# A change to a kernel

A Trainium2 kernel in raw Bass. Each change is traced through the code before it is run; then its result is given, and at the end why.

## The inputs

From the reference program:

~~~python
D_MODEL = 1024
BATCH = 1
SEQ = 512
DEPTH = 2
GRID_W = 64
CTX_LEN = 256
N_Q_HEADS = 8
N_KV_HEADS = 2
GROUP = N_Q_HEADS // N_KV_HEADS
HEAD_DIM = 64
ATTN_WIDTH = N_Q_HEADS * HEAD_DIM
KV_WIDTH = N_KV_HEADS * HEAD_DIM
CONV_WIDTH = D_MODEL - ATTN_WIDTH
IN_WIDTH = ATTN_WIDTH + 2 * KV_WIDTH + 2 * CONV_WIDTH
CONV_KERNEL = 31
CONV_PAD = CONV_KERNEL // 2
WINDOW = 128
BLOCK_Q = 128
SPAN = BLOCK_Q + 2 * WINDOW
D_FF = -(-8 * D_MODEL // (3 * 256)) * 256
ROPE_BASE = 10000.0
ROPE_HALF = HEAD_DIM // 2
ROPE_FREQS = HEAD_DIM // 4
EPS = 1e-6
NEG_INF = -1e30
SCALE = HEAD_DIM ** -0.5
kernel_name = "hybrid_swa_conformer_dit"
_drawn_inputs = setup_inputs
def setup_inputs(seed: int = 0) -> dict:
    key = jax.random.key(seed)
    ks = jax.random.split(key, 20)
    f32 = jnp.float32
    nrm = lambda k, shape, s: jax.random.normal(k, shape, f32) * s
    return {
        "x": nrm(ks[0], (BATCH, SEQ, D_MODEL), 1.0),
        "c": nrm(ks[1], (BATCH, D_MODEL), 1.0),
        "ctx": nrm(ks[2], (BATCH, CTX_LEN, D_MODEL), 1.0),
        "c_ctx": nrm(ks[3], (D_MODEL,), 1.0),
        "w_ada": nrm(ks[4], (DEPTH, D_MODEL, 6 * D_MODEL), D_MODEL ** -0.5),
        "b_ada": nrm(ks[5], (DEPTH, 6 * D_MODEL), 0.02),
        "g_mix": 1.0 + nrm(ks[6], (DEPTH, D_MODEL), 0.05),
        "w_in": nrm(ks[7], (DEPTH, D_MODEL, IN_WIDTH), D_MODEL ** -0.5),
        "attn_sink": nrm(ks[8], (DEPTH, N_Q_HEADS), 1.0),
        "w_dw": nrm(ks[9], (DEPTH, CONV_KERNEL, CONV_WIDTH), CONV_KERNEL ** -0.5),
        "b_dw": nrm(ks[10], (DEPTH, CONV_WIDTH), 0.02),
        "ln_g": 1.0 + nrm(ks[11], (DEPTH, CONV_WIDTH), 0.05),
        "ln_b": nrm(ks[12], (DEPTH, CONV_WIDTH), 0.02),
        "g_attn_out": 1.0 + nrm(ks[13], (DEPTH, ATTN_WIDTH), 0.05),
        "g_conv_out": 1.0 + nrm(ks[14], (DEPTH, CONV_WIDTH), 0.05),
        "w_out": nrm(ks[15], (DEPTH, D_MODEL, D_MODEL), D_MODEL ** -0.5),
        "g_ffn": 1.0 + nrm(ks[16], (DEPTH, D_MODEL), 0.05),
        "w_gate_up": nrm(ks[17], (DEPTH, D_MODEL, 2 * D_FF), D_MODEL ** -0.5),
        "w_down": nrm(ks[18], (DEPTH, D_FF, D_MODEL), D_FF ** -0.5),
        "g_final": 1.0 + nrm(ks[19], (D_MODEL,), 0.05),
    }
def setup_inputs(seed=0):
    import zlib
    import numpy as np
    out = dict(_drawn_inputs(seed))
    spreads = {}
    factors = {'attn_sink': 8.0, 'b_dw': 3.931, 'ln_b': 5.275}
    for name, (base, spread) in spreads.items():
        noise = np.random.default_rng([zlib.crc32(name.encode()), seed]).standard_normal(out[name].shape)
        drawn = base * np.exp(spread * noise) if base else spread * noise
        out[name] = __import__('jax').numpy.asarray(drawn.astype(out[name].dtype))
    for name, factor in factors.items():
        out[name] = (out[name] * factor).astype(out[name].dtype)
    return out
~~~

## The kernel

This version passes the check below. Parts that the changes do not touch are left out, as marked.

~~~python
import math
from contextlib import ExitStack
import numpy as np
import concourse.bass as bass
from concourse import mybir
F32, F32R, BF16 = mybir.dt.float32, mybir.dt.float32r, mybir.dt.bfloat16
ALU, ACT, AX = mybir.AluOpType, mybir.ActivationFunctionType, mybir.AxisListType
P = 128
D = 1024
DT = D // P
DEPTH = 2
N, L = 512, 256
T = N + L
TB, NB, LB = T // P, N // P, L // P
HEADS, KV, HD = 8, 2, 64
GRP = HEADS // KV
AW = HEADS * HD
CW = D - AW
CT = CW // P
TAPS = 31
PAD = TAPS // 2
HC = N + 2
HW = HC + L + 2
D_FF = 2816
FT = D_FF // P
CHUNKS = (8, 8, 6)
GRID_W, FREQS = 64, HD // 4
EPS = 1e-6
SCALE = HD ** -0.5
# ... lines 30 to 34 left out
ZW = PAD + N + PAD + L + PAD + 3
# ... lines 36 to 42 left out
    OFF[name_] = n_
    n_ += width_
# ... lines 45 to 51 stand in the diff
FIRST, USES = {}, {}
n_ = m_ = 0
# ... lines 54 to 69 left out
def queries(layer):
    return [(g, b, [t for tiles in KEY_TILES[b] for t in tiles]) for g in range(KV)
            for b in range(TB if layer == 0 else NB)]
class Chain:
    def __init__(self, engine, sem):
        self.engine, self.sem, self.n = engine, sem, 0
    def link(self, instruction):
        instruction.then_inc(self.sem, 1)
        self.n += 1
        self.engine.wait_ge(self.sem, self.n)
def hybrid_backbone(nc, xT, params, w_ada, w_conv, w_mix, w_out, w_gu, w_dn0, w_dn1, w_dn2,
                    rope, ident_in, masks_in, out):
    with ExitStack() as ctx:
        def sb(name, shape, dt=F32):
            return ctx.enter_context(nc.sbuf_tensor(name, shape, dt))
        def sem(name):
            return ctx.enter_context(nc.semaphore(name))
# ... lines 87 to 93 left out
        ssum = sb("ssum", [P, T])
        sq = [sb(f"sq{j}", [P, T]) for j in range(2)]
        tmp = [sb(f"tmp{j}", [P, T]) for j in range(2)]
        act_out = sb("act_out", [P, T])
        ada_row = act_out[:, 0:AGW // 4]
        rs = sb("inv_root", [P, T])
        shifted = sb("shift_product", [P, 2, 2])
        shifted_rot = sb("shift_product_rotated", [P, 2])
        scratch = sb("diagonals", [P, T])
# ... lines 103 to 116 left out
        nmax = sb("neg_max", [P, 4])
        nsink = sb("nsink", [P, DEPTH, HEADS])
# ... lines 119 to 124 stand in the diff
            with ExitStack() as s:
                z = s.enter_context(nc.sbuf_tensor("z_padded", [P, CT, ZW], F32))
# ... lines 127 to 132 stand in the diff
                zr = [s.enter_context(nc.sbuf_tensor(f"z_shifted{j}", [P, SH, RW], F32)) for j in range(2)]
            with ExitStack() as s:
                ada_first = [s.enter_context(nc.sbuf_tensor(f"ada_first{j}", [P, AGW], F32)) for j in range(DT - 1)]
            with ExitStack() as s:
                s.enter_context(nc.sbuf_tensor("gap_conv", [P, CT * (ZW + T)], F32))
                ada_in_u = s.enter_context(nc.sbuf_tensor("ada_in_u", [P, AGW], F32))
            with ExitStack() as s:
                s.enter_context(nc.sbuf_tensor("gap_ff", [P, 2 * max(CHUNKS) * T], F32))
# ... lines 141 to 144 left out
        with ExitStack() as s:
            prob = s.enter_context(nc.sbuf_tensor("prob", [P, 3, 5 * P], F32))
            V = s.enter_context(nc.sbuf_tensor("v_tokens", [P, TB, KV * HD], F32))
            s.enter_context(nc.sbuf_tensor("gap", [P, CT * HW - 5 * P * 3 - TB * KV * HD], F32))
            aT = s.enter_context(nc.sbuf_tensor("attn_out", [P, CT, T], F32))
            s.enter_context(nc.sbuf_tensor("gap2", [P, CT * (HW - T)], F32))
            PT = s.enter_context(nc.sbuf_tensor("probT", [P, 2, 5, GRP, P], F32))
# ... lines 152 to 158 stand in the diff
        par_in, x_in, const_in, mask_in = sem("par_in"), sem("x_in"), sem("const_in"), sem("mask_in")
        raw_in = [sem(f"raw_in{j}") for j in range(2)]
        ada_in = [sem(f"ada_in{j}") for j in range(2)]
        first_in = [sem(f"ada_first_in{j}") for j in range(DT)]
        wd_in = [sem(f"w_conv_in{j}") for j in range(2)]
        zr_in = [sem(f"z_shifted_in{j}") for j in range(2)]
        y_out = sem("out_stored")
        w_high, w_low = sem("w_high_ready"), sem("w_low_ready")
        gemm = sem("gemm_tile_done")
        slot_free = [sem(f"slot_read_out{j}") for j in range(2)]
# ... lines 169 to 171 left out
        sum_ok, tok_mm, tok_root = sem("feature_sum_ready"), sem("token_mean_done"), sem("token_root_done")
        diag_ok, bc_ok = sem("diagonal_ready"), sem("stat_broadcast_done")
        sq_ok, sq_used = sem("square_ready"), sem("square_added")
        high_ok, h_ok, rs_ok = sem("h_high_ready"), sem("h_tile_ready"), sem("inv_root_ready")
        sh_high, sh_ok, sh_out = sem("shift_high_ready"), sem("shift_ready"), sem("gated_tile_ready")
        x_added, gate_ok, z_ok, ff_ok = sem("x_tile_added"), sem("gate_ready"), sem("z_ready"), sem("ff_product_ready")
        conv_mm, conv_ok, zpad = sem("conv_sums_done"), sem("conv_tile_copied"), sem("z_padding_zero")
        r_ok, qk_high, qk_ok = sem("rope_done"), sem("qk_high_ready"), sem("qk_ready")
        v_ok, v_tr, v_ready = sem("v_copied"), sem("v_transposed"), sem("v_ready")
        s_ok, max_ok, exp_ok, prob_ok = sem("scores_done"), sem("max_ready"), sem("exp_ready"), sem("prob_ready")
        row_ok, sink_ok, recip_ok = sem("row_max_ready"), sem("sink_added"), sem("inv_sum_ready")
# ... lines 183 to 188 stand in the diff
        def col(name, i, layer=0):
            o = (layer * LAYER_COLS if name not in ("g_final", "cond") else 0) + OFF[name] + i
            return par[:, o:o + 1]
        def streams(context):
            return [(0, N, 0)] + ([(N, T, 1)] if context else [])
# ... lines 194 to 197 left out
        def tok_cols(context, of_h):
            return [(0, 0, N)] + ([(1, *((HC, HC + L) if of_h else (N, T)))] if context else [])
        def product(slot, context):
            if context:
                return wide[:, 1024 * slot:1024 * slot + T], lambda ap: ap[:, 0:T]
            return bank[:, 2 * slot:2 * slot + 2, 0:N // 2], lambda ap: ap[:, 0:N].rearrange("p (h n) -> p h n", h=2)
        def gains(layer, which, context, k):
# ... lines 205 to 222 stand in the diff
        group_index = {g: i for i, g in enumerate(groups)}
        ADA_IN = {(0, "u"): 1, (0, "qkv"): 2, (0, "dn0"): 3, (0, "dn1"): 4, (0, "dn2"): 5}
# ... lines 225 to 240 left out
                ADA_PLACES[g, k] = (tile, ada_in[place], 16 * uses[place], last_use[place])
                last_use[place] = g * DT + k + 1
# ... lines 243 to 251 stand in the diff
            sp.dma_start(par[:], params).then_inc(par_in, 16)
            def load_ada(unit):
                tile, landed, _, free = ADA_PLACES[unit]
# ... lines 255 to 300 left out
        def _(pe):
            mm = nc.tensor.matmul
            def ada_unit(unit):
                k = unit[1]
                tile, landed, count, _ = ADA_PLACES[unit]
# ... lines 306 to 310 left out
            def ada_turn(g):
                pe.wait_ge(ada_rowed, g + 1)
# ... lines 313 to 331 stand in the diff
                    last = mm(bank[:, BC + 1, 0:L], ones[:], con, start=True, stop=True)
                last.then_inc(bc_ok, 1)
            def tile_product(w, k0_w, slot, ktiles, rhsH, rhsL, k0_rhs, cols, ready=None, after=()):
                for k in range(ktiles):
                    if ready is not None:
                        pe.wait_ge(ready[0], ready[1] + k + 1)
                    for n, (weights, rhs) in enumerate(((wH, rhsH), (wH, rhsL), (wL, rhsH))):
                        for bk, a, b in cols:
                            last = mm(bank[:, 2 * slot + bk, 0:b - a], weights[w][:, k0_w + k, :],
                                      rhs[:, k0_rhs + k, a:b], start=(k == 0 and n == 0),
                                      stop=(k == ktiles - 1 and n == 2))
                    if k == ktiles - 1:
                        last.then_inc(gemm, 1)
                    for at, issue in after:
                        if at == k:
                            issue()
# ... lines 348 to 367 left out
            def phase(layer, name, ktiles, rhsH, rhsL, cols, ready=None, key=None, blocks=TB):
# ... lines 369 to 384 left out
                            conv_tile(layer, CONV_AFTER[name, 2 * i + j])
                if loop:
# ... lines 387 to 405 stand in the diff
                def scores(n):
                    q, i = order[n]
                    g, b, keys = qs[q]
                    u = unit0 + n
                    if n == 0:
# ... lines 411 to 417 stand in the diff
                    parts, at = [], first
                    for tiles in KEY_TILES[b]:
# ... lines 420 to 442 left out
                def values(q, m):
                    g, b, keys = qs[q]
# ... lines 445 to 450 stand in the diff
                        last = mm(bank[HD * odd:HD * odd + HD, BC + n % 2, 0:2 * P], V[:, keys[m], HD * g:HD * g + HD],
                                  PT[:, n % 2, m, 2 * odd:2 * odd + 2, :].rearrange("p h q -> p (h q)"),
# ... lines 453 to 458 left out
                for b in range(TB):
                    last = nc.tensor.transpose(wide[:, 512 * PTB + P * b:512 * PTB + P * b + P],
                                               tmp[1][:, P * b:P * b + P], ident[:])
# ... lines 462 to 467 stand in the diff
                        scores(n + 4)
# ... lines 469 to 484 left out
            for layer in range(DEPTH):
# ... lines 486 to 490 left out
                for i in range(PAIRS_OF["qkv"]):
                    for j in range(2):
                        turn = i + j == 0 and (layer, "qkv") in TURN_IN
                        keys_or_values = 2 * i + j in (0, 5)
                        gemm_block(layer, "qkv", i, j, DT, hH, hL, mod_cols(context or keys_or_values),
                                   after=[(DT - 1, lambda: ada_turn(TURN_IN[layer, "qkv"]))] if turn else ())
                        for u in ada_units(layer, "qkv", 2 * i + j):
# ... lines 498 to 508 stand in the diff
                          (layer, "n2") if c == 0 else None, blocks)
                    phase(layer, f"dn{c}", tiles, aH, aL, tok_cols(context, False), (ff_low, layer * FT + sum(CHUNKS[:c])))
# ... lines 511 to 513 left out
        def _(act):
            f = nc.scalar.activation
            def split_high(layer, name, i, j):
                step = 4 if name in ("oa", "ob") else 2
                done = 2 * USES[layer, name] + (2 * j + 2 if step == 4 else j + 1)
                act.wait_ge(gemm, i * step + done)
                act.wait_ge(raw_in[j], i * 16 + 16 * (FIRST[layer, name] + 2))
                k = ktiles_after(layer, name, i)
                f(wH[j][:, 0:k, :], raw[j][:, 0:k, :], ACT.Copy).then_inc(w_high, 1)
# ... lines 523 to 526 left out
            def square(series, layer, k, src):
                n = sq_index[layer, series] + k
                if n >= 2:
                    act.wait_ge(sq_used, n - 1)
                w = src.shape[-1]
                f(sq[n % 2][:, 0:w], src, ACT.Square).then_inc(sq_ok, 1)
            def root(key, blocks):
                act.wait_ge(tok_mm, root_index[key] + 1)
                f(per_tok[:, 0, 0:blocks], bank[:, SMALL, 0:blocks], ACT.Sqrt, bias=eps[:]).then_inc(tok_root, 1)
            def copy_root(key, width):
                act.wait_ge(bc_ok, stat_index[key] + 1)
                f(rs[:, 0:width], wide[:, 512 * BC:512 * BC + width], ACT.Copy).then_inc(rs_ok, 1)
            def high(k, src, scales):
                for a, b, scale in scales:
                    last = f(hH[:, k, hcols(a, b)], src[:, a:b], ACT.Copy, scale=scale)
                last.then_inc(high_ok, 1)
            def shift_high(layer, shift):
                for at in (N, HW - 2):
                    last = f(hH[:, :, at:at + 2], mod[:, layer, shift * DT:(shift + 1) * DT, :], ACT.Copy)
                last.then_inc(sh_high, 1)
            def ada_rows(g):
# ... lines 548 to 550 left out
                f(ada_row, bank[:, ADA, :], ACT.Copy).then_inc(ada_rowed, 1)
# ... lines 552 to 554 left out
            def conv_copy(layer, k, width):
# ... lines 556 to 562 stand in the diff
                def exponential(n):
# ... lines 564 to 570 left out
                    f(esink[:, c:c + 1], col("sink", qs[q][0] * GRP + i, layer), ACT.Exp,
                      bias=nmax[:, c:c + 1]).then_inc(exp_ok, 1)
                def prob_turned(n):
# ... lines 574 to 579 left out
                    f(PT[:, group % 2, 0:w, i % 2 * 2 + i // 2, :],
                      wide[:, 512 * PTB:512 * PTB + P * w].rearrange("p (k q) -> p k q", k=w), ACT.Copy).then_inc(pt_ok, 1)
                act.wait_ge(v_tr, layer + 1)
                f(V[:], wide[:, 512 * PTB:512 * PTB + T].rearrange("p (t c) -> p t c", t=TB), ACT.Copy).then_inc(v_ready, 1)
                for n in range(-3, len(order)):
                    if n >= 0:
# ... lines 586 to 591 stand in the diff
              ACT.Silu).then_inc(cond_ok, 1)
# ... lines 593 to 598 left out
            f(maskb[:].rearrange("p m t -> p (m t)"), act_out[:, 0:2 * P], ACT.Copy).then_inc(casts_ok, 1)
# ... lines 600 to 608 left out
            for layer in range(DEPTH):
# ... lines 610 to 629 left out
                for i in range(3):
                    for j in range(2):
# ... lines 632 to 644 left out
                        else:
                            act.wait_ge(slot_free[1], USES[layer, "qkv"] + 3)
# ... lines 647 to 692 stand in the diff
                for c, tiles in enumerate(CHUNKS):
                    gu, dn = f"gu{c}", f"dn{c}"
                    ff = layer * FT + sum(CHUNKS[:c])
                    def gu_pair(i):
                        split_high(layer, gu, i, 0)
                        act.wait_ge(slot_free[0], i + (USES[layer, gu] + 1))
# ... lines 699 to 735 left out
        def _(dve):
            chain = Chain(dve, dve_self)
            tt, stt, ts = nc.vector.tensor_tensor, nc.vector.scalar_tensor_tensor, nc.vector.tensor_scalar
            def f32(ap):
                return ap.bitcast(F32)
            def split_low(layer, name, i, j):
                dve.wait_ge(w_high, i * 2 + (2 * FIRST[layer, name] + j + 3))
                k = ktiles_after(layer, name, i)
                tt(wL[j][:, 0:k, :], raw[j][:, 0:k, :], f32(wH[j][:, 0:k, :]), ALU.subtract).then_inc(w_low, 1)
            def add_square(series, layer, k, width):
                n = sq_index[layer, series] + k
                dve.wait_ge(sq_ok, n + 1)
                if k:
                    dve.wait_ge(sq_used, n)
                    tt(ssum[:, 0:width], ssum[:, 0:width], sq[n % 2][:, 0:width], ALU.add).then_inc(sq_used, 1)
                else:
                    nc.vector.tensor_copy(ssum[:, 0:width], sq[n % 2][:, 0:width]).then_inc(sq_used, 1)
            def sum_done(series, layer, tiles):
                dve.wait_ge(sq_used, sq_index[layer, series] + tiles)
                nc.vector.tensor_copy(mx[:, 0:1], ssum[:, 0:1]).then_inc(sum_ok, 1)
            def diagonal(key, blocks):
                n = root_index[key] + 1
                dve.wait_ge(tok_root, n)
                chain.link(nc.vector.reciprocal(per_tok[:, 1, 0:blocks], per_tok[:, 0, 0:blocks]))
                for b in range(blocks):
                    last = ts(diag[:, b, :], ident[:], per_tok[:, 1, b:b + 1], None, ALU.mult)
                last.then_inc(diag_ok, 1)
            def low(n, k, src, scales):
                dve.wait_ge(high_ok, n + 1)
                for a, b, scale in scales:
                    last = stt(out=hL[:, k, hcols(a, b)], in0=src[:, a:b], scalar=scale,
                               in1=f32(hH[:, k, hcols(a, b)]), op0=ALU.mult, op1=ALU.subtract)
                last.then_inc(h_ok, 1)
            def shift_low(layer, shift):
                dve.wait_ge(sh_high, 2 * layer + (1 if shift == 0 else 2))
                for at in (N, HW - 2):
                    last = tt(hL[:, :, at:at + 2], mod[:, layer, shift * DT:(shift + 1) * DT, :],
                              f32(hH[:, :, at:at + 2]), ALU.subtract)
                last.then_inc(sh_ok, 1)
# ... lines 775 to 799 left out
            def update(layer, slot, use, gate, t, context):
                dve.wait_ge(slot_free[slot], use)
                for a, b, v in streams(context):
                    xt = x[:, t, a:b]
                    last = stt(out=xt, in0=bank[:, 2 * slot + (a >= N), 0:b - a],
# ... lines 805 to 811 stand in the diff
                for a, b, v in streams(context):
# ... lines 813 to 819 stand in the diff
                def row_max(n):
# ... lines 821 to 850 left out
                for n in range(-3, len(order)):
# ... lines 852 to 857 left out
                    if n + 4 < len(order):
# ... lines 859 to 871 stand in the diff
                scale_product(j, split)
                split_low(layer, "qkv", t // 2, j)
                dve.wait_ge(slot_free[j], USES[layer, "qkv"] + t // 2 + 1)
# ... lines 875 to 899 left out
            for layer in range(DEPTH):
# ... lines 901 to 925 left out
                for i in range(3):
                    for j in range(2):
# ... lines 928 to 943 left out
                        else:
                            dve.wait_ge(gemm, 2 * USES[layer, "qkv"] + t + 1)
                            dve.wait_ge(qk_ok, 5 * layer + 4)
                            scale_product(1, True)
# ... lines 948 to 1014 stand in the diff
                    gu, dn = f"gu{c}", f"dn{c}"
                    ff = layer * FT + sum(CHUNKS[:c])
                    def gu_pair(i):
                        dve.wait_ge(gemm, i * 2 + (2 * USES[layer, gu] + 1))
                        scale_product(0, context)
                        split_low(layer, gu, i, 0)
                        dve.wait_ge(gemm, i * 2 + (2 * USES[layer, gu] + 2))
# ... lines 1022 to 1071 left out
        def _(pool):
# ... lines 1073 to 1096 left out
            for layer in range(DEPTH):
# ... lines 1098 to 1104 left out
                if layer:
                    pool.wait_ge(ada_mm, DT * (ADA_IN[0, "qkv"] + 1))
                for k in range(2):
                    load_conv(layer, k)
                for k in range(CT):
# ... lines 1110 to 1121 stand in the diff
    return KTILES[min(p, PAIRS - 1)] if isinstance(i, int) else KTILES[FIRST[layer, name]]
def weight_blocks(w, outs, k_tiles):
    blocks = np.stack([np.concatenate([w[:, P * k:P * k + P, o:o + P] for k in ks], axis=2)
# ... lines 1125 to 1147 left out
    return rope, np.eye(P, dtype=np.float32), masks
# ... lines 1149 to 1161 left out
    q_k_v, half = AW + 2 * KV * HD, AW + 2 * KV * HD + CW
# ... lines 1163 to 1188 left out
~~~

## The check

Each version is built for the chip and then run in the instruction-level simulator with its race detector on. The run must end, and the outputs must be finite and agree with the reference within bounds. A version can fail by a data race, a semaphore race, a deadlock, NaN or inf, wrong values, a read of memory that it has not written, or a refusal by the build. The simulator fills memory that was never written with NaN and refuses most reads of bytes that still belong to an earlier tile. The race detector takes semaphore waits and drains, with what follows from them, as order. Queue order serves between TensorE's matmuls and transposes, except in the row-tile case below; on another engine it does not order a compute instruction's write after an earlier compute instruction's read, whatever the distance. It also counts as data races, when nothing orders them, two engines on one PSUM bank and 32-partition quadrant, reads included; two matmuls from different row tiles of one tiling mode into one bank and quadrant; and two Pool instructions in which different Q7 cores both read or both write the same 16 partitions, the cores being counted from each operand's start partition. A wait on an engine's compute instruction covers its earlier compute instructions. Most reads of SBUF or PSUM bytes last written under another tensor's name are refused, padding included.

## Change 1, to the kernel above

~~~diff
--- before.py
+++ after.py
@@ -45,7 +45,7 @@
 LAYER_COLS = n_
 OFF["g_final"], OFF["cond"] = DEPTH * LAYER_COLS, DEPTH * LAYER_COLS + DT
 COLS = DEPTH * LAYER_COLS + DT + 2 * DT
-PHASES = [("u", 4, 8), ("qkv", 3, 8), ("oa", 2, 8), ("ob", 2, 8)]
+PHASES = [("u", 4, 8), ("qkv", 3, 8), ("ob", 2, 8), ("oa", 2, 8)]
 for c_, k_ in enumerate(CHUNKS):
     PHASES += [(f"gu{c_}", k_, 8), (f"dn{c_}", 4, k_)]
 PAIRS_OF = {name_: pairs_ for name_, pairs_, _ in PHASES}
@@ -119,6 +119,7 @@
         esink = sb("esink", [P, 4])
         psums = sb("psums", [P, 4])
         eps = sb("eps", [P, 1])
+        sum_mark = sb("sum_mark", [P, 1])
         with ExitStack() as h_scope:
             hH = h_scope.enter_context(nc.sbuf_tensor("h_high", [P, DT, HW], F32R))
             hL = h_scope.enter_context(nc.sbuf_tensor("h_low", [P, DT, HW], F32R))
@@ -127,6 +128,12 @@
                 cv = s.enter_context(nc.sbuf_tensor("conv", [P, CT, T], F32))
                 K2 = s.enter_context(nc.sbuf_tensor("k_stacked", [P, KV, 2, T], F32R))
                 Q2 = s.enter_context(nc.sbuf_tensor("q_stacked", [P, HEADS, T], F32R))
+            with ExitStack() as s:
+                conv_high = s.enter_context(nc.sbuf_tensor("conv_high", [P, CT, ZW], F32R))
+                conv_low = s.enter_context(nc.sbuf_tensor("conv_low", [P, CT, T], F32R))
+                s.enter_context(nc.sbuf_tensor("gap_k_stacked", [P, KV * 2 * T], F32))
+                attn_high = s.enter_context(nc.sbuf_tensor("attn_high", [P, CT, T], F32R))
+                attn_low = s.enter_context(nc.sbuf_tensor("attn_low", [P, CT, T], F32R))
             with ExitStack() as s:
                 s.enter_context(nc.sbuf_tensor("gap_z_conv", [P, CT * (ZW + T)], F32))
                 s.enter_context(nc.sbuf_tensor("gap_k", [P, KV * 2 * T + HEADS * T - 2 * SH * RW], F32))
@@ -152,7 +159,7 @@
         bank = ctx.enter_context(nc.psum_tensor("banks", [P, 8, 512], F32))
         wide = bank[:].rearrange("p b n -> p (b n)")
         ADA, SMALL, BC, PTB = 4, 5, 6, 4
-        probs = [prob[:, 0, :], prob[:, 1, :], prob[:, 2, :], sq[1][:, 0:5 * P]]
+        probs = [prob[:, 0, :], prob[:, 1, :], prob[:, 2, :], act_out[:, 0:5 * P]]
         def score_place(u, keys):
             at = 1024 * (u % 2) + (P if len(keys) == 5 else 0)
             return wide[:, at:at + P * len(keys)]
@@ -183,6 +190,8 @@
         pt_ps, pt_ok = sem("prob_transposed"), sem("probT_ready")
         pv_ok, a_ok = sem("pv_done"), sem("attn_group_ready")
         ln_d, ln_y, ln_s = sem("conv_centred"), sem("conv_scaled"), sem("conv_silu_done")
+        conv_sum, conv_hi, conv_lo = sem("conv_sum_ready"), sem("conv_high_ready"), sem("conv_low_ready")
+        an_ok = sem("attn_normalised")
         ff_high, ff_low = sem("ff_high_ready"), sem("ff_low_ready")
         y_ok = sem("out_tile_ready")
         dve_self, pool_self = sem("dve_self"), sem("pool_self")
@@ -205,18 +214,20 @@
             return [(a, b, gain[:, layer, which, k, v:v + 1]) for a, b, v in streams(context)]
         def shift_cols(slot):
             return bank[:, 2 * slot + 1, L:L + 2]
-        STATS = [(l, s) for l in range(DEPTH) for s in ("n1", "an", "mean", "var", "cn", "n2")] + [(DEPTH, "n1")]
+        STATS = [(l, s) for l in range(DEPTH) for s in ("n1", "mean", "var", "cn", "an", "n2")] + [(DEPTH, "n1")]
+        sum_index = {s: i for i, s in enumerate([s for s in STATS if s[1] in ("n1", "an", "n2")])}
+        conv_sum_index = {s: i for i, s in enumerate([s for s in STATS if s[1] in ("mean", "var", "cn")])}
         stat_index = {s: i for i, s in enumerate(STATS)}
         root_index = {s: i for i, s in enumerate([s for s in STATS if s[1] != "mean"])}
-        rs_index = {s: i for i, s in enumerate([s for s in STATS if s[1] not in ("mean", "var")])}
+        rs_index = {s: i for i, s in enumerate([s for s in STATS if s[1] not in ("mean", "an")])}
         h_index, n = {}, 0
         for s in STATS[:-1]:
-            if s[1] in ("n1", "an", "cn", "n2"):
+            if s[1] in ("n1", "an", "n2"):
                 h_index[s] = n
-                n += CT if s[1] in ("an", "cn") else DT
+                n += CT if s[1] == "an" else DT
         sq_index, n = {}, 0
         for l in range(DEPTH):
-            for s, tiles in [("x", DT)] * (l == 0) + [("an", CT), ("var", CT), ("cn", CT), ("ob", DT), ("dn2", DT)]:
+            for s, tiles in [("x", DT)] * (l == 0) + [("var", CT), ("cn", CT), ("an", CT), ("oa", DT), ("dn2", DT)]:
                 sq_index[l, s] = n
                 n += tiles
         groups = [(l, q) for l in range(DEPTH) for q in range(len(queries(l)))]
@@ -243,9 +254,6 @@
         for k in range(DT):
             ADA_PLACES[0, k] = (ada_first[k][:] if k < DT - 1 else ada_raw[:], first_in[k], 16, 0)
         CONV_AFTER = {("u", 5): 0, ("u", 6): 1, ("u", 7): 2, ("qkv", 0): 3}
-        STAT_AFTER = {"oa": {0: [(3, "an", 0)], 1: [(1, "an", 1)], 2: [(0, "mean", 1)], 3: [(3, "var", 0)],
-                             4: [(2, "var", 1)]},
-                      "ob": {1: [(3, "cn", 0), (3, "cn", 1)]}}
         block = ctx.enter_context(nc.Block())
         @block.sync
         def _(sp):
@@ -313,19 +321,28 @@
                 for j in range(4):
                     last = nc.tensor.transpose(bank[:, SMALL, P * j:P * j + P], ada_row[:, P * j:P * j + P], ident[:])
                 last.then_inc(ada_tr, 1)
+            def sum_ready(key):
+                if key[1] in ("mean", "var", "cn"):
+                    pe.wait_ge(conv_sum, conv_sum_index[key] + 1)
+                else:
+                    pe.wait_ge(sum_ok, sum_index[key] + 1)
             def stat_tokens(key, blocks):
-                pe.wait_ge(sum_ok, stat_index[key] + 1)
+                sum_ready(key)
                 width = mean_col[:, 0:1] if key[1] in ("n1", "n2") else mean_col[:, 1:2]
                 for b in range(blocks):
                     last = mm(bank[:, SMALL, b:b + 1], ssum[:, P * b:P * b + P], width, start=True, stop=True)
                 last.then_inc(tok_mm, 1)
             def stat_broadcast(key, blocks):
                 if key[1] == "mean":
-                    pe.wait_ge(sum_ok, stat_index[key] + 1)
-                    pe.wait_ge(rs_ok, rs_index[key[0], "an"] + 1)
+                    sum_ready(key)
+                    pe.wait_ge(conv_ok, CT * (key[0] + 1))
                     lat, con = ssum[:, 0:N], ssum[:, N:T]
                 else:
                     pe.wait_ge(diag_ok, root_index[key] + 1)
+                    if key[1] == "cn":
+                        pe.wait_ge(a_ok, group_index[key[0], len(queries(key[0])) - 1] + 1)
+                    if key[1] == "an":
+                        pe.wait_ge(rs_ok, rs_index[key[0], "cn"] + 1)
                     lat, con = scratch[:, 0:N], scratch[:, N:T]
                 last = mm(bank[:, BC, 0:N], ones[:], lat, start=True, stop=True)
                 if blocks > NB:
@@ -387,19 +404,25 @@
                     with pe.Fori(1, pairs) as i:
                         for j in range(2):
                             gemm_block(layer, name, i, j, ktiles, rhsH, rhsL, cols)
-            def out_phase(layer, name, half, blocks):
+            def out_phase(layer, name, blocks):
+                high, low = (conv_high, conv_low) if name == "ob" else (attn_high, attn_low)
                 for t in range(DT):
                     i, j, m = t // 4, t // 2 % 2, t % 2
                     if m == 0:
                         pe.wait_ge(w_low, 2 * (FIRST[layer, name] + i) + j + 1)
-                    if t >= 2 or half:
+                    if t >= 2 or name == "oa":
                         pe.wait_ge(slot_free[m], USES[layer, name] + t // 2)
-                    stats = [(k, lambda which=which, part=part:
-                              (stat_broadcast if part else stat_tokens)((layer, which), blocks))
-                             for k, which, part in STAT_AFTER[name].get(t, ())]
-                    tile_product(j, 4 * m, m, CT, hH, hL, CT * half, tok_cols(blocks == TB, True),
-                                 (h_ok, h_index[layer, "cn" if half else "an"]) if t == 0 else None, stats)
-            def attention(layer):
+                    if name == "ob" and t == 0:
+                        pe.wait_ge(conv_lo, CT * (layer + 1))
+                    tile_product(j, 4 * m, m, CT, high, low, 0, tok_cols(blocks == TB, False),
+                                 (h_ok, h_index[layer, "an"]) if name == "oa" and t == 0 else None)
+                    if name == "ob" and t == 0:
+                        stat_broadcast((layer, "cn"), blocks)
+                    if name == "ob" and t == 2:
+                        stat_tokens((layer, "an"), blocks)
+                    if name == "ob" and t == 4:
+                        stat_broadcast((layer, "an"), blocks)
+            def attention(layer, blocks):
                 qs = queries(layer)
                 order = [(q, i) for q in range(len(qs)) for i in range(GRP)]
                 unit0 = GRP * group_index[layer, 0]
@@ -411,7 +434,7 @@
                         pe.wait_ge(qk_ok, 5 * (layer + 1))
                         pe.wait_ge(conv_ok, CT * (layer + 1))
                         for j in range(2):
-                            pe.wait_ge(slot_free[j], USES[layer, "oa"])
+                            pe.wait_ge(slot_free[j], USES[layer, "ob"])
                     if u >= 2:
                         pe.wait_ge(exp_ok, u - 1)
                     first = 1024 * (u % 2) + (P if len(keys) == 5 else 0)
@@ -445,6 +468,8 @@
                     n = group_index[layer, q]
                     if m == 0:
                         pe.wait_ge(pt_ok, GRP * (n + 1))
+                        if q == 0:
+                            pe.wait_ge(rs_ok, rs_index[layer, "var"] + 1)
                         if n >= 2:
                             pe.wait_ge(a_ok, n - 1)
                     for odd in range(2):
@@ -462,6 +487,7 @@
                 last.then_inc(v_tr, 1)
                 for n in range(1, 4):
                     scores(n)
+                stat_broadcast((layer, "var"), blocks)
                 for n in range(len(order)):
                     turn(n)
                     if n + 4 < len(order):
@@ -498,11 +524,16 @@
                             ada_unit(u)
                         if ("qkv", 2 * i + j) in CONV_AFTER:
                             conv_tile(layer, CONV_AFTER["qkv", 2 * i + j])
+                        if 2 * i + j == 1:
+                            stat_broadcast((layer, "mean"), blocks)
+                        if 2 * i + j == 4:
+                            stat_tokens((layer, "var"), blocks)
                 if (layer, "qkv") in ADA_IN:
                     ada_turn(ADA_IN[layer, "qkv"])
-                attention(layer)
-                out_phase(layer, "oa", 0, blocks)
-                out_phase(layer, "ob", 1, blocks)
+                attention(layer, blocks)
+                stat_tokens((layer, "cn"), blocks)
+                out_phase(layer, "ob", blocks)
+                out_phase(layer, "oa", blocks)
                 pe.wait_ge(sh_ok, 2 * layer + 2)
                 for c, tiles in enumerate(CHUNKS):
                     phase(layer, f"gu{c}", DT, hH, hL, mod_cols(context), (h_ok, h_index[layer, "n2"]) if c == 0 else None,
@@ -556,7 +587,23 @@
                 act.wait_ge(conv_mm, CT * layer + k + 1)
                 f(cv[:, k, 0:width], wide[:, 512 * BC:512 * BC + width], ACT.Identity, bias=col("b_dw", k, layer))\
                     .then_inc(conv_ok, 1)
-            def attention(layer):
+            def conv_norm(layer, n, width):
+                if n == 0:
+                    act.wait_ge(slot_free[1], USES[layer, "ob"])
+                    copy_root((layer, "var"), width)
+                elif n == 7:
+                    for k in range(CT):
+                        act.wait_ge(ln_y, CT * layer + k + 1)
+                        f(cv[:, k, 0:width], z[:, k, 0:width], ACT.Silu, bias=col("ln_b", k, layer),
+                          scale=col("ln_g", k, layer)).then_inc(ln_s, 1)
+                elif n in (8, 9, 10, 11):
+                    k = n - 8
+                    act.wait_ge(ln_s, CT * layer + k + 1)
+                    square("cn", layer, k, cv[:, k, 0:width])
+                elif n in (12, 13, 14, 15):
+                    k = n - 12
+                    f(conv_high[:, k, 0:width], cv[:, k, 0:width], ACT.Copy, scale=col("g_conv", k, layer)).then_inc(conv_hi, 1)
+            def attention(layer, width):
                 qs = queries(layer)
                 order = [(q, i) for q in range(len(qs)) for i in range(GRP)]
                 unit0 = GRP * group_index[layer, 0]
@@ -586,6 +633,8 @@
                         prob_turned(n)
                     if n + 3 < len(order):
                         exponential(n + 3)
+                    if n >= 0:
+                        conv_norm(layer, n, width)
             act.wait_ge(par_in, 16)
             act.wait_ge(consts, 4)
             f(cond[:, :, 0:2], par[:, OFF["cond"]:OFF["cond"] + 2 * DT].rearrange("p (k v) -> p k v", v=2),
@@ -647,46 +696,36 @@
                             for a, b, v in streams(True):
                                 last = f(tmp[1][:, a:b], tmp[1][:, a:b], ACT.Identity, bias=shifted[:, 1, v:v + 1])
                             last.then_inc(v_ok, 1)
+                        if t == 2:
+                            for k in range(CT):
+                                act.wait_ge(ln_d, CT * layer + k + 1)
+                                square("var", layer, k, z[:, k, 0:width])
+                        if t == 4:
+                            root((layer, "var"), blocks)
                 ada_after(layer, "qkv")
-                attention(layer)
+                attention(layer, width)
+                root((layer, "cn"), blocks)
                 act.wait_ge(a_ok, group_index[layer, len(queries(layer)) - 1] + 1)
                 for k in range(CT):
-                    high(k, aT[:, k, :], [(a, b, col("g_attn", k, layer)) for a, b, _ in streams(context)])
-                for k in range(CT):
                     square("an", layer, k, aT[:, k, 0:width])
-                root((layer, "an"), blocks)
-                copy_root((layer, "an"), width)
-                for t in range(DT):
-                    if t % 2:
-                        split_high(layer, "oa", t // 4, t // 2 % 2)
-                    if t == 1:
-                        for k in range(CT):
-                            act.wait_ge(ln_d, CT * layer + k + 1)
-                            square("var", layer, k, z[:, k, 0:width])
-                    if t == 4:
-                        root((layer, "var"), blocks)
-                    if t == 5:
-                        for k in range(CT):
-                            act.wait_ge(ln_y, CT * layer + k + 1)
-                            f(cv[:, k, 0:width], z[:, k, 0:width], ACT.Silu, bias=col("ln_b", k, layer)).then_inc(ln_s, 1)
-                            act.wait_ge(ln_s, CT * layer + k + 1)
-                            high(CT + k, cv[:, k, :], [(a, b, col("g_conv", k, layer)) for a, b, _ in streams(context)])
-                            square("cn", layer, k, cv[:, k, 0:width])
-                root((layer, "cn"), blocks)
-                shift_high(layer, 3)
-                act.wait_ge(slot_free[1], USES[layer, "ob"])
                 copy_root((layer, "cn"), width)
                 for t in range(DT):
                     if t % 2:
                         split_high(layer, "ob", t // 4, t // 2 % 2)
-                    if t == DT - 1:
-                        act.wait_ge(gemm, 2 * USES[layer, "gu0"])
-                        for k in range(CT, t):
-                            high(k, x[:, k, :], gains(layer, 1, context, k))
-                    act.wait_ge(x_added, 2 * DT * layer + DT + t + 1)
-                    if t < CT or t == DT - 1:
-                        high(t, x[:, t, :], gains(layer, 1, context, t))
-                    square("ob", layer, t, x[:, t, 0:width])
+                    if t == 2:
+                        root((layer, "an"), blocks)
+                    if t == 5:
+                        for k in range(CT):
+                            act.wait_ge(an_ok, CT * layer + k + 1)
+                            f(attn_high[:, k, 0:width], aT[:, k, 0:width], ACT.Copy).then_inc(high_ok, 1)
+                for t in range(DT):
+                    if t % 2:
+                        split_high(layer, "oa", t // 4, t // 2 % 2)
+                    act.wait_ge(slot_free[t % 2], USES[layer, "oa"] + t // 2 + 1)
+                    if t == 1:
+                        shift_high(layer, 3)
+                    high(t, x[:, t, :], gains(layer, 1, context, t))
+                    square("oa", layer, t, x[:, t, 0:width])
                 root((layer, "n2"), blocks)
                 act.wait_ge(slot_free[1], USES[layer, "gu0"])
                 copy_root((layer, "n2"), width)
@@ -805,7 +844,7 @@
                                scalar=mod[:, layer, bass.ds(t + gate * DT, 1), v], in1=xt, op0=ALU.mult, op1=ALU.add)
                 last.then_inc(slot_free[slot], 1)
             def gate_out(layer, name, t, context):
-                n = 2 * DT * layer + (DT if name == "ob" else 0) + t
+                n = DT * layer + t
                 dve.wait_ge(gemm, 2 * USES[layer, name] + t + 1)
                 if n >= 2:
                     dve.wait_ge(x_added, n - 1)
@@ -813,7 +852,7 @@
                     last = stt(out=tmp[t % 2][:, a:b], in0=bank[:, 2 * (t % 2) + (a >= N), 0:b - a],
                                scalar=mod[:, layer, 2 * DT + t, v:v + 1], in1=rs[:, a:b], op0=ALU.mult, op1=ALU.mult)
                 last.then_inc(slot_free[t % 2], 1)
-            def attention(layer):
+            def attention(layer, width):
                 qs = queries(layer)
                 order = [(q, i) for q in range(len(qs)) for i in range(GRP)]
                 unit0 = GRP * group_index[layer, 0]
@@ -859,13 +898,18 @@
                         neg_max(n + 4)
                     if 0 <= n + 2 < len(order):
                         divide(n + 2)
+                    if n in (16, 17, 18, 19):
+                        k = n - 16
+                        dve.wait_ge(conv_hi, CT * layer + k + 1)
+                        stt(out=conv_low[:, k, 0:width], in0=cv[:, k, 0:width], scalar=col("g_conv", k, layer),
+                            in1=f32(conv_high[:, k, 0:width]), op0=ALU.mult, op1=ALU.subtract).then_inc(conv_lo, 1)
                     if n % GRP == 0 and n >= 2 * GRP:
                         group_out(n // GRP - 2)
                 group_out(len(qs) - 2)
                 group_out(len(qs) - 1)
             def rope(layer, t, j, context, split):
                 turned = [(m + FREQS) % 32 for m in range(32)]
-                r, rot = tmp[j], sq[0]
+                r, rot = tmp[j], scratch
                 dve.wait_ge(gemm, 2 * USES[layer, "qkv"] + t + 1)
                 if layer + t:
                     dve.wait_ge(r_ok, 5 * layer + t)
@@ -948,67 +992,53 @@
                             split_low(layer, "qkv", i, j)
                         if t == 1:
                             ada_after(layer, "u")
+                            dve.wait_ge(bc_ok, stat_index[layer, "mean"] + 1)
+                            for k in range(CT):
+                                for a, b, _v in streams(context):
+                                    last = stt(out=z[:, k, a:b], in0=wide[:, 512 * BC + a:512 * BC + b], scalar=-1.0 / CW,
+                                               in1=cv[:, k, a:b], op0=ALU.mult, op1=ALU.add)
+                                last.then_inc(ln_d, 1)
+                        if t == 4:
+                            diagonal((layer, "var"), blocks)
                 ada_after(layer, "qkv")
-                attention(layer)
-                n = h_index[layer, "an"]
-                for k in range(CT):
-                    low(n + k, k, aT[:, k, :], [(a, b, col("g_attn", k, layer)) for a, b, _ in streams(context)])
+                attention(layer, width)
+                diagonal((layer, "cn"), blocks)
+                dve.wait_ge(tok_mm, root_index[layer, "cn"] + 1)
                 for k in range(CT):
                     add_square("an", layer, k, width)
                 sum_done("an", layer, CT)
-                dve.wait_ge(conv_ok, CT * (layer + 1))
-                diagonal((layer, "an"), blocks)
-                chain.link(tt(ssum[:, 0:width], cv[:, 0, 0:width], cv[:, 1, 0:width], ALU.add))
-                chain.link(tt(ssum[:, 0:width], ssum[:, 0:width], cv[:, 2, 0:width], ALU.add))
-                tt(ssum[:, 0:width], ssum[:, 0:width], cv[:, 3, 0:width], ALU.add).then_inc(sum_ok, 1)
-                dve.wait_ge(rs_ok, rs_index[layer, "an"] + 1)
-                for t in range(DT - 2):
-                    if t == 4:
-                        diagonal((layer, "var"), blocks)
-                    gate_out(layer, "oa", t, context)
-                    if t % 2:
-                        split_low(layer, "oa", t // 4, t // 2 % 2)
-                    if t == 1:
-                        dve.wait_ge(bc_ok, stat_index[layer, "mean"] + 1)
-                        for k in range(CT):
-                            for a, b, _v in streams(context):
-                                last = stt(out=z[:, k, a:b], in0=wide[:, 512 * BC + a:512 * BC + b], scalar=-1.0 / CW,
-                                           in1=cv[:, k, a:b], op0=ALU.mult, op1=ALU.add)
-                            last.then_inc(ln_d, 1)
-                        for k in range(CT):
-                            add_square("var", layer, k, width)
-                        sum_done("var", layer, CT)
-                    if t == 4:
-                        dve.wait_ge(bc_ok, stat_index[layer, "var"] + 1)
-                        for k in range(CT):
-                            dve.wait_ge(sq_ok, sq_index[layer, "var"] + k + 1)
-                            zk = z[:, k, 0:width]
-                            stt(out=zk, in0=zk, scalar=col("ln_g", k, layer), in1=wide[:, 512 * BC:512 * BC + width],
-                                op0=ALU.mult, op1=ALU.mult).then_inc(ln_y, 1)
-                n = h_index[layer, "cn"]
-                for k in range(CT):
-                    low(n + k, CT + k, cv[:, k, :], [(a, b, col("g_conv", k, layer)) for a, b, _ in streams(context)])
-                    add_square("cn", layer, k, width)
-                    if k in (1, 2):
-                        gate_out(layer, "oa", DT - 3 + k, context)
-                sum_done("cn", layer, CT)
-                split_low(layer, "oa", 1, 1)
-                diagonal((layer, "cn"), blocks)
-                shift_low(layer, 3)
                 dve.wait_ge(rs_ok, rs_index[layer, "cn"] + 1)
-                n = h_index[layer, "n2"]
                 for t in range(DT):
                     gate_out(layer, "ob", t, context)
                     if t % 2:
                         split_low(layer, "ob", t // 4, t // 2 % 2)
+                    if t == 2:
+                        diagonal((layer, "an"), blocks)
+                    if t == 4:
+                        dve.wait_ge(bc_ok, stat_index[layer, "an"] + 1)
+                        for k in range(CT):
+                            stt(out=aT[:, k, 0:width], in0=aT[:, k, 0:width], scalar=col("g_attn", k, layer),
+                                in1=wide[:, 512 * BC:512 * BC + width], op0=ALU.mult, op1=ALU.mult).then_inc(an_ok, 1)
+                    if t == 6:
+                        for k in range(CT):
+                            dve.wait_ge(high_ok, h_index[layer, "an"] + k + 1)
+                            tt(attn_low[:, k, 0:width], aT[:, k, 0:width], f32(attn_high[:, k, 0:width]),
+                               ALU.subtract).then_inc(h_ok, 1)
+                n = h_index[layer, "n2"]
+                for t in range(DT):
+                    dve.wait_ge(gemm, 2 * USES[layer, "oa"] + t + 1)
+                    dve.wait_ge(x_added, DT * layer + t + 1)
+                    update(layer, t % 2, USES[layer, "oa"] + t // 2, 2, t, context)
+                    if t % 2:
+                        split_low(layer, "oa", t // 4, t // 2 % 2)
+                    if t == 1:
+                        shift_low(layer, 3)
                     if t:
-                        add_square("ob", layer, t - 1, width)
-                        if t <= CT:
-                            low(n + t - 1, t - 1, x[:, t - 1, :], gains(layer, 1, context, t - 1))
-                for t in range(CT, DT):
-                    low(n + t, t, x[:, t, :], gains(layer, 1, context, t))
-                add_square("ob", layer, DT - 1, width)
-                sum_done("ob", layer, DT)
+                        add_square("oa", layer, t - 1, width)
+                        low(n + t - 1, t - 1, x[:, t - 1, :], gains(layer, 1, context, t - 1))
+                low(n + DT - 1, DT - 1, x[:, DT - 1, :], gains(layer, 1, context, DT - 1))
+                add_square("oa", layer, DT - 1, width)
+                sum_done("oa", layer, DT)
                 diagonal((layer, "n2"), blocks)
                 dve.wait_ge(rs_ok, rs_index[layer, "n2"] + 1)
                 for c, tiles in enumerate(CHUNKS):
@@ -1110,12 +1140,34 @@
                     shift_z(layer, k)
                     if k >= 2:
                         load_conv(layer, k)
-                for n in range(2 * DT):
-                    name, t = ("oa", "ob")[n // DT], n % DT
-                    pool.wait_ge(slot_free[t % 2], USES[layer, name] + t // 2 + 1)
-                    w = T if layer == 0 else N
-                    if n >= DT:
-                        pool.wait_ge(x_added, 2 * DT * layer + n - DT + 1)
+                w = T if layer == 0 else N
+                pool.wait_ge(conv_ok, CT * layer + 2)
+                chain.link(nc.gpsimd.tensor_tensor(ssum[:, 0:w], cv[:, 0, 0:w], cv[:, 1, 0:w], ALU.add))
+                pool.wait_ge(conv_ok, CT * layer + 3)
+                chain.link(nc.gpsimd.tensor_tensor(ssum[:, 0:w], ssum[:, 0:w], cv[:, 2, 0:w], ALU.add))
+                pool.wait_ge(conv_ok, CT * layer + 4)
+                nc.gpsimd.tensor_tensor(ssum[:, 0:w], ssum[:, 0:w], cv[:, 3, 0:w], ALU.add).then_inc(conv_sum, 1)
+                def sum_squares(series):
+                    n = sq_index[layer, series]
+                    pool.wait_ge(sq_ok, n + 2)
+                    nc.gpsimd.tensor_tensor(ssum[:, 0:w], sq[n % 2][:, 0:w], sq[(n + 1) % 2][:, 0:w], ALU.add)\
+                        .then_inc(sq_used, 2)
+                    for k in (2, 3):
+                        pool.wait_ge(sq_ok, n + k + 1)
+                        pool.wait_ge(sq_used, n + k)
+                        nc.gpsimd.tensor_tensor(ssum[:, 0:w], ssum[:, 0:w], sq[(n + k) % 2][:, 0:w], ALU.add)\
+                            .then_inc(sq_used, 1)
+                    pool.wait_ge(sq_used, n + 4)
+                    nc.gpsimd.tensor_copy(sum_mark[:], ssum[:, 0:1]).then_inc(conv_sum, 1)
+                pool.wait_ge(bc_ok, stat_index[layer, "mean"] + 1)
+                sum_squares("var")
+                pool.wait_ge(rs_ok, rs_index[layer, "var"] + 1)
+                for k in range(CT):
+                    nc.gpsimd.tensor_tensor(z[:, k, 0:w], z[:, k, 0:w], rs[:, 0:w], ALU.mult).then_inc(ln_y, 1)
+                pool.wait_ge(tok_mm, root_index[layer, "var"] + 1)
+                sum_squares("cn")
+                for t in range(DT):
+                    pool.wait_ge(slot_free[t % 2], USES[layer, "ob"] + t // 2 + 1)
                     nc.gpsimd.tensor_tensor(x[:, t, 0:w], x[:, t, 0:w], tmp[t % 2][:, 0:w], ALU.add).then_inc(x_added, 1)
 def ktiles_after(layer, name, i):
     p = FIRST[layer, name] + (i if isinstance(i, int) else 0) + 1
~~~

### Trace

1. Hunks in order.
- `PHASES`: ob now precedes oa, which moves `FIRST` and `USES`.
- `sum_mark` is a new [P,1] tile.
- New overlays: `conv_high` on z, `conv_low` on cv, `attn_high` and `attn_low` on Q2.
- `probs[3]` moves from sq[1] to act_out.
- New semaphores `conv_sum`, `conv_hi`, `conv_lo`, `an_ok`; new order of stats, squares and h indices.
- PE: mean and var statistics in qkv and attention (banks 5, 6, 7); `out_phase` rewritten.
- ACT: `conv_norm` inside attention; new output loops.
- DVE: `gate_out` only for ob, `update` for oa, rope's `rot` is scratch.
- Pool: channel sums, sums of squares, z times rs, eight x additions per layer.

2. Overlay sizes. z is 4·816 = 3264 elements, cv 3072, K2 3072, Q2 6144. `conv_high` is 3264, `conv_low` 3072, the gap 3072, and the two attn tiles 3072 each. Every start coincides with its victim. `sum_mark` is tiny.

3. Counts. Per layer `conv_sum` gets mean, var, cn = 3. `sum_ok` gets an, oa, dn2 after the initial n1, matching `sum_index`. `rs_ok` follows n1, var, cn, n2. `high_ok` and `h_ok` per layer are 8+4+8 = 20, matching `h_index`. `x_added` is 8 per layer; `gate_out` waits n-1 with n = 8·layer+t. At layer 1, t=0 this is 7, which frees tmp[0]. These agree.

4. Mean. Pool waits `conv_ok` 4·layer+2, +3, +4 and chains its ssum additions. Could n1's ssum still be in use? `conv_ok` follows conv matmuls issued after PE's n1 token reads, so no. PE after qkv t=1 waits `conv_sum` and `conv_ok`, so banks 6 and 7 have been copied out. DVE waits `bc_ok` before writing z; conv's reads of z precede `conv_ok`. A cycle would need ACT's copy of conv tile 3 to sit behind qkv t=2; the lines placing that copy are left out. PE issues that conv tile after t=0, and nothing printed makes its copy late.

5. Var squares. ACT at t=2 waits `ln_d`, then writes sq. Square k=2 needs `sq_used` n+1; Pool's first addition consumes both squares and lifts n to n+2. Square k=3 needs n+2. Pool then waits `sq_ok` n+3 and `sq_used` n+2. No slot is overwritten early. The increment of 2 is unusual: the Trainium skill's key constraints list compute increments by 1, but state no refusal of a larger value. It remains a small build risk.

6. Is `sq_used` raised by two engines without order? Pool starts var after `sq_ok` n+2, whose square waited `sq_used` ≥ n, so every DVE increment is in. DVE starts an after `dve.wait_ge(tok_mm, root_index[layer, "cn"] + 1)`, which follows Pool's cn marker. DVE's oa comes after its own an. The increments are ordered.

7. Bank 5. PE's var tokens at t=4 could meet DVE's read of the ada transposes. `ln_d` is issued after `ada_after(layer, "u")` on DVE, and leads through `sq_ok` and `conv_sum` to PE. The later ada turn waits `ada_rowed`; the body of ACT's `ada_after` is left out, but its call stands after `root` at t=4. V's transposes follow V's bias step, which is issued after `root` too. The cn tokens come after values of the last query waited `pt_ok`, so ACT has left bank 5.

8. Scratch. Rope writes `rot` in scratch and then `diagonal` writes it at t=4. DVE queue order does not settle a write after a read. `chain.link(reciprocal)` waits on `dve_self` before the diagonal is written, and that covers earlier DVE reads. PE reads the var diagonal in attention; the next DVE write is cn's, behind `tok_root`, hence behind PE. Layer 1's rope waits `gemm`, after the n1 broadcast.

9. Var broadcast, banks 6 and 7. It waits `diag_ok`, issued after DVE's z centring read the mean. Values for q=0 waits `rs_ok` var, so bank 6 is not overwritten before ACT's n=0 copy. Cycle? ACT n=0 needs turn(0), which PE reaches after a broadcast needing only the diagonal from qkv. ACT's exponentials 0 to 2 run at n=-3 to -1, so scores(3) can proceed. None.

10. conv_norm. At n=0 the wait on `slot_free[1]` covers all qkv readers of rs. Pool waits `rs_ok` and scales z; its last `sq_ok` wait covers ACT's squares of z. At n=7 ACT waits all four `ln_y`, then Silu with scale ln_g and bias ln_b, the same affine map as before. At n=8..11 it waits `ln_s`. So at n=12, writing `conv_high` over z is behind the Silu reads, by those four waits. DVE at n=16..19 waits `conv_hi`, which covers ACT's reads of cv[k], and overwrites cv[k] elementwise in place. Layer 1 has 32 units, so n=19 exists. DVE at 16 needs ACT at 12, which needs probabilities and maxima DVE has issued by then.

11. cn finish. Pool waits `tok_mm` var before reusing ssum, and ACT's cn squares need only Pool's progress. PE waits `conv_lo` 4·(layer+1) before ob tile 0. The cn broadcast waits `a_ok` of the last group, so banks 6 and 7 are free of `group_out`.

12. an. DVE rebuilds ssum after cn's tokens. Tokens at PE t=2 hit bank 5 after `diag_ok` cn, hence after ACT's root. The broadcast at t=4 waits `rs_ok` cn. DVE scales aT after `sq_ok` for all its squares; ACT copies after `an_ok` at t=5; DVE subtracts after `high_ok` at t=6. Q2's score reads lie behind that chain. For the cycle, PE t=4 needs DVE's diagonal at t=2, ACT's root at t=2 needs PE tile 2, and PE tile 3 is not needed by either. It closes.

13. oa. Tiles use `(h_ok, h_index[layer, "an"])`. The product is already normalised, so `update` with gate 2 omits rs correctly. `x_added` for t is waited before the update. Question: does `high(t, ...)` for t≥4 or `shift_high` destroy aT, which lies under hH[4..7]? ACT waits oa's `slot_free`, incremented by DVE after its t=6 subtraction. aT is finished. hL lies over PT, whose PE reads precede `gemm`. ACT square t=2 needs the addition DVE performs at t=1; ACT's `shift_high` needs only DVE update 1.

14. act_out as `probs[3]`. One earlier reader is PE's transpose of ada_row, issued before the scores, so `s_ok` orders ACT's exponential after it. Width 640 fits 768.

15. Hidden users of Q2's bytes. The tile after `gap_ff` starts at 12288, inside `attn_high` (9408 to 12480). The SP wait that opens it is left out, as are the SP order for oa and ob weights and the host packing. Neither can be decided from the printed lines. z_shifted also ends there, but layer 1's conv work sits behind the feed-forward. aH and aL are written after gate/up products, behind PE's reads.

16. Weighing: no printed hazard survives. The riskiest new access is ACT writing `conv_high` over z after its own Silu reads, closed by `act.wait_ge(ln_s, CT * layer + k + 1)` for all four k. The doubled increment, unseen weight order and unseen ada load keep some doubt. The forecast is that the version passes.

Verdict before the run: it passes the check (chance of passing: 72 in 100).

### Result

The version passed the check. It also gave the right result on a Trainium2 chip.

## Why change 1 passed

A near version failed with a data race:

~~~text
RaceCondition: Single-core race (core 0)
WRITE(sq0) without proper synchronization with prior op READ(sq0) which is Pool instruction #86, but this WRITE is only synchronized with Pool instructions through #85.
Prior Instruction I-11713 :  PL TensorTensor wait:S[square_added]>=10 out=[dt.float32@ssum_set:[[768, 128], [1, 768]]] in=[dt.float32@ssum_set:[[768, 128], [1, 768]], dt.float32@sq0_set:[[768, 128], [1, 768]]] op=AluOpType.add  update:S[square_added]++1
[cut]
~~~

From that version to this one:

~~~diff
--- before.py
+++ after.py
@@ -910,5 +910,5 @@
             def rope(layer, t, j, context, split):
                 turned = [(m + FREQS) % 32 for m in range(32)]
-                r, rot = tmp[j], sq[0]
+                r, rot = tmp[j], scratch
                 dve.wait_ge(gemm, 2 * USES[layer, "qkv"] + t + 1)
                 if layer + t:
~~~

Change 1 moves the variance work into the qkv phase. ACT squares z into `sq` at t == 2, and Pool sums the squares while DVE is still in `rope` for later tiles. Before the change `rot` could be `sq[0]`, because the var squares came only in the oa phase. Now the line `r, rot = tmp[j], scratch` keeps rope's temporary off those buffers.

The near version differs only there. Its message names a Pool read of sq0 after `S[square_added]>=10`. At layer 0 `sq_index` puts x at 0 to 7 and var at 8 to 11, so this is the var addition with k = 2, reading `sq[10 % 2]`. The writer is not named; it is likely rope's `rot` at tile 3 or 4. Its printed waits (`gemm`, `r_ok`, `slot_free`, and `w_high` in `split_low`) do not cover that Pool addition, and the message says the write is ordered only through Pool #85.

`scratch` is safe. The var diagonal overwrites it only after `chain.link(nc.vector.reciprocal(...))`, whose wait covers rope's earlier DVE accesses. Layer 1's rope waits on `gemm`, behind PE's diagonal reads. The rule is the check's: a wait must order the write after another engine's read. The Trainium skill likewise says engines run in parallel and synchronize only through semaphores.

The trace in hindsight. The forecast was right. Step 8 decided the new place: it closed scratch against the diagonals through the chained reciprocal and the PE order. The trace never asked why `rot` left `sq[0]`. Step 5 tested the `sq` slots against ACT's squares only, and the riskiest access named in step 16 was another one, `conv_high`.

Step 2 is false in "Every start coincides with its victim": `attn_low` starts at 9408 + 3072 = 12480, in the middle of Q2, which runs from 9408 to 15552.

Steps 4, 7 and 15 leaned in part on left-out lines. The pass settles the increment of 2 in step 5 for the build. The passing runs show no fault from the weight order and the ada load in step 15.

To carry over. When work that fills shared temporaries moves to an earlier phase and another engine, list every other user of those buffers in that phase, here rope's `rot`, and find the wait that orders each write after the new engine's reads.
